# A change to a kernel

A Trainium2 kernel in raw Bass. Each change is traced through the code before it is run; then its result is given, and at the end why.

## The inputs

From the reference program:

~~~python
D_MODEL = 1024
BATCH = 1
SEQ = 256
DEPTH = 2
MEM_LEN = 256
XA_HEADS = 4
XA_HEAD_DIM = D_MODEL // XA_HEADS
D_FF = 256 * ((8 * D_MODEL // 3 + 255) // 256)
BRANCH_W = D_MODEL // 2
S5_GROUP = 16
S5_GROUPS = BRANCH_W // S5_GROUP
S5_STATE = 64
LRU_HEADS = 8
LRU_HEAD_DIM = BRANCH_W // LRU_HEADS
LRU_CONV = 4
LRU_C = 8.0
RW_HEAD_DIM = 64
RW_HEADS = BRANCH_W // RW_HEAD_DIM
RW_DECAY_RANK = 64
RW_A_RANK = 64
RW_GATE_RANK = 128
RW_COLS = 3 * BRANCH_W + RW_DECAY_RANK + RW_A_RANK + RW_GATE_RANK
N_BRANCH = 3
IN_COLS = BRANCH_W + 2 * BRANCH_W + RW_COLS + N_BRANCH * D_MODEL
IN_SPLITS = [BRANCH_W, 2 * BRANCH_W, 3 * BRANCH_W, 3 * BRANCH_W + RW_COLS]
RW_SPLITS = [BRANCH_W, 2 * BRANCH_W, 3 * BRANCH_W, 3 * BRANCH_W + RW_DECAY_RANK,
             3 * BRANCH_W + RW_DECAY_RANK + RW_A_RANK]
ALPHA = (2 * DEPTH) ** 0.25
BETA = (8 * DEPTH) ** -0.25
LN_EPS = 1e-5
RW_GN_EPS = 64e-5
kernel_name = "hybrid_s5_rglru_rwkv7_deepnorm_trunk"
~~~

The reference program's inputs, by name, type and shape:

~~~text
x: float32 [1, 256, 1024]
mem: float32 [1, 256, 1024]
ffn1_wg: float32 [2, 1024, 2816]
ffn1_wu: float32 [2, 1024, 2816]
ffn1_wd: float32 [2, 2816, 1024]
ln1_g: float32 [2, 1024]
ln1_b: float32 [2, 1024]
w_in: float32 [2, 1024, 6400]
s5_lam_re: float32 [2, 32, 64]
s5_lam_im: float32 [2, 32, 64]
s5_log_dt: float32 [2, 32]
s5_b_re: float32 [2, 32, 64, 16]
s5_b_im: float32 [2, 32, 64, 16]
s5_c_re: float32 [2, 32, 16, 64]
s5_c_im: float32 [2, 32, 16, 64]
s5_d: float32 [2, 512]
s5_glu_w1: float32 [2, 512, 1024]
s5_glu_w2: float32 [2, 512, 1024]
lru_conv_w: float32 [2, 4, 512]
lru_conv_b: float32 [2, 512]
lru_wa: float32 [2, 8, 64, 64]
lru_ba: float32 [2, 512]
lru_wx: float32 [2, 8, 64, 64]
lru_bx: float32 [2, 512]
lru_lambda: float32 [2, 512]
lru_w_out: float32 [2, 512, 1024]
rw_mu: float32 [2, 1792]
rw_w0: float32 [2, 512]
rw_w_up: float32 [2, 64, 512]
rw_a0: float32 [2, 512]
rw_a_up: float32 [2, 64, 512]
rw_g_up: float32 [2, 128, 512]
rw_k_k: float32 [2, 512]
rw_k_a: float32 [2, 512]
rw_r_k: float32 [2, 8, 64]
rw_ln_g: float32 [2, 512]
rw_ln_b: float32 [2, 512]
rw_w_out: float32 [2, 512, 1024]
mix_w_out: float32 [2, 1024, 1024]
ln2_g: float32 [2, 1024]
ln2_b: float32 [2, 1024]
xa_wq: float32 [2, 1024, 1024]
xa_wkv: float32 [2, 1024, 2048]
xa_wo: float32 [2, 1024, 1024]
ln3_g: float32 [2, 1024]
ln3_b: float32 [2, 1024]
ffn2_wg: float32 [2, 1024, 2816]
ffn2_wu: float32 [2, 1024, 2816]
ffn2_wd: float32 [2, 2816, 1024]
ln4_g: float32 [2, 1024]
ln4_b: float32 [2, 1024]
~~~

## The kernel

This version passes the check below. Parts that the changes do not touch are left out, as marked.

~~~python
from contextlib import ExitStack
import concourse.bass as bass
import numpy as np
from concourse import mybir
ALU = mybir.AluOpType
ACT = mybir.ActivationFunctionType
AX = mybir.AxisListType
F32 = mybir.dt.float32
F32R = mybir.dt.float32r
P = 128
D = 1024
T = 256
M = 256
L = 2
F = 2816
W = 512
NF = F // P
ND = D // P
# ... lines 19 to 33 left out
SPLIT = 3
# ... lines 35 to 46 left out
ROWS_B = [(f"ln{n}_{x}", ND) for n in range(4) for x in "gb"]
# ... lines 48 to 51 left out
    at, where = start, {}
# ... lines 53 to 56 left out
CCOL, NCONST = columns(CONST)
# ... lines 58 to 82 left out
def ffn_items(i):
    out = []
    for j in range(NF // 2):
        out += [(f"g{i}", j), (f"u{i}", j)]
        if i == 0 and j == 8:
            out.append(("cT", 0))
        if i == 0 and j == 1:
            out.append(("rowsT", 0))
        if j >= 1:
            out.append((f"d{i}", j - 1))
    return out + [(f"d{i}", NF // 2 - 1)]
def plan():
    zs = [("z", j) for j in (0, 1, 6, 7, 8, 9, 10, 11, 12, 2, 3, 4, 5)]
    mid = [("gate", j) for j in range(4)] + [("w1", 0), ("w2", 0), ("w1", 1), ("w2", 1)]
    mid += [("gate", j) for j in range(4, 8)] + [("lru", 0), ("lru", 1)] + [("gate", j) for j in range(8, 12)]
    mid += [("memT", 0)] + [("k", j) for j in range(4)] + [("v", 0), ("rw", 0), ("rw", 1), ("v", 1)]
    mid += [("mix", j) for j in range(4)] + [("v", 2), ("v", 3)]
# ... lines 100 to 110 stand in the diff
POOL_LO = [("g0", 0, 0), ("g1", 0, 0), ("z", 0, 0)]
SPLIT_AT = {}
LO_AT = {}
for _n, _x in enumerate(PIECES * L):
    if _x[0] not in PLAIN:
        _who = "pool" if _x in POOL_LO else "dve"
        SPLIT_AT[_n] = len(SPLIT_AT)
        LO_AT[_n] = (_who, sum(w == _who for w, _ in LO_AT.values()))
SPLITS = list(SPLIT_AT)
ROTA = [(x, b) for x in PLAN for b in range(BANKS_OF.get(x[0], 0))]
ROTA_AT = {x: n for n, x in enumerate(ROTA)}
ZORD = [x[1] for x in PLAN if x[0] == "z"]
def trunk(nc, io, consts, out):
    with ExitStack() as ctx:
        cursor = [(nc.sbuf_base + 63) // 32 * 32]
        def sb(name, n, dtype=F32):
            t = nc.alloc_sbuf_tensor_at(name, [P, n], dtype, offset=cursor[0])
            cursor[0] += 4 * n
            return t, cursor[0] - 4 * n
        def rounded(name, place, at, *dims):
            n = 1
            for d in dims:
                n *= d
            return view(nc.alloc_sbuf_tensor_at(name, [P, n], F32R, offset=place + 4 * at), 0, *dims)
        per_layer, layer = {}, [0]
        def sem(name, n=None):
            s = nc.alloc_semaphore(name)
            per_layer[s.name] = n
            return s
        def at(s, n):
            return s, layer[0] * per_layer[s.name] + n
        raw, raw_at = sb("ring_raw", RAW * PIECE)
# ... lines 143 to 149 stand in the diff
        reg_z, _ = sb("region_z", 4 * T + RWT * (T + 1) + 4 * (T + 3) + 4 * T + 6)
        work, w_at = sb("work", 10240)
        cst, _ = sb("constants", (NCONST + 7) // 8 * 8)
        pcol, _ = sb("param_columns", 2 * P)
        small, _ = sb("small", 512)
        wgate, _ = sb("lru_gate_weights", 2 * NW * P)
        ups, _ = sb("up_weights", 2 * W)
        bT, _ = sb("s5_b", 2 * NW * P)
        cT, _ = sb("s5_c", 2 * NW * P)
        def view(region, at, *dims):
            n = 1
            for d in dims:
                n *= d
            v = region[:, at:at + n]
            if len(dims) == 1:
                return v
            names = "abcd"[:len(dims)]
            return v.rearrange(f"p ({' '.join(names)}) -> p {' '.join(names)}",
                               **{x: d for x, d in zip(names[1:], dims[1:])})
# ... lines 169 to 171 left out
        def ccol(k):
            a = CCOL["cols"][0]
            return cst[:, a + k:a + k + 1]
        HALF_PI, TINY, GNE, NEG_HALF, LNE, ONE, ZERO = (ccol(k) for k in range(7))
        ident = const("ident")
        def pc(name, k=0, n=1):
            a = (PCOL_A if name in PCOL_A else PCOL_B)[name][0]
# ... lines 179 to 184 stand in the diff
        BK = view(reg_a, 4096, NW, NC, 2, C)
        attn_p = view(reg_a, 0, XH, NT, M)
        attn_pT = view(reg_a, 2048, XH, 2, T)
        oT = [rounded("oT_hi", a_at, 4096, ND, T), rounded("oT_lo", w_at, 8192, ND, T)]
        cosT = view(reg_r, 0, NS, H)
        sinT = view(reg_r, 2048, NS, H)
# ... lines 191 to 197 left out
        memT = [rounded("memT_hi", r_at, 0, ND, M), rounded("memT_lo", r_at, 2048, ND, M)]
        kmT = view(reg_r, 4096, ND, M)
# ... lines 200 to 233 left out
        sil = [view(work, 4096 + 512 * i, 512) for i in range(2)]
        htmp = [view(work, 5120 + 512 * i, 512) for i in range(2)]
        bt_tmp = [view(work, 8192 + 256 * i, NS, 16) for i in range(2)]
        c_tmp = [view(work, 8704 + 512 * i, NS, 32) for i in range(2)]
        xf = view(work, 6144, ND, T)
        qT = view(work, 4096, ND, T)
        merged_r = [rounded("merged_hi", w_at, 5120, ND, T), rounded("merged_lo", w_at, 7168, ND, T)]
# ... lines 241 to 264 left out
        u_, w_, w2_, pl = (small_cols(n, NW) for n in ("u", "w", "w2", "pl"))
# ... lines 266 to 270 left out
        banks = [ctx.enter_context(nc.psum_tensor(f"bank{b}", [P, 512], F32)) for b in range(4)]
        upper = ctx.enter_context(nc.psum_tensor("banks4to7", [P, 2048], F32))
# ... lines 273 to 279 left out
        def rota(kind, j, b=0):
            return ROTA_AT[((kind, j), b)] % 4
# ... lines 282 to 292 left out
        s_piece = sem("piece_multiplied", len(PIECES))
        s_hi = sem("weights_hi")
        s_lo = {"dve": sem("weights_lo_dve"), "pool": sem("weights_lo_pool")}
        s_hh = sem("hidden_hi", NF)
        s_hl = sem("hidden_lo", NF)
        s_xTp = sem("xT_lo_from_pool", 8)
        s_mh = sem("merged_hi", 4)
        s_ml = sem("merged_lo", 4)
        s_memTl = sem("memory_lo", 4)
        s_oh = sem("o_hi", 4)
        s_par = sem("parameters_loaded", 16 * N_PAR_DMA)
        s_raw = sem("s5_matrices_loaded", 16 * 13)
        s_lnw = sem("ln_weights_loaded", 128)
# ... lines 306 to 311 stand in the diff
        s_lnv = sem("ln_variance", 8)
        s_lnr = sem("ln_rstd", 8)
        s_lnb = sem("ln_bias", 4)
        s_lnc = sem("ln_second_tile_centred", 4)
        s_xha = sem("xT_hi_from_act", 8)
        s_xhd = sem("xT_hi_from_dve", 8)
# ... lines 318 to 408 left out
        s_sc = sem("scores", 4)
        s_mx = sem("score_max", 4)
        s_ex2 = sem("softmax_exp", 4)
        s_pn = sem("softmax_normalised", 4)
        s_pT = sem("p_turned", 4)
        s_pTe = sem("p_turned_evac", 4)
# ... lines 415 to 426 stand in the diff
                return s_bce, b + 1
            if kind == "bT":
                return s_bce, 2 + b + 1
            if kind == "k0":
                return s_bce, 7
            if kind == "s5o":
                return s_y5d, j + 1
            if kind == "memT":
# ... lines 435 to 439 left out
            if kind == "w2":
                return s_glu, 2 * j + b + 1
            if kind == "w1":
# ... lines 443 to 456 left out
        def source(l, kind, j, m):
            def rows(w, k0, nk, c0, n):
                part = w[l, bass.ds(k0 * P, nk * P), bass.ds(c0, n)]
                return part.rearrange("(k p) n -> p k n", p=P), nk, n
            if kind in PLAIN:
                w = {"w1": "s5_glu_w1", "w2": "s5_glu_w2", "lru": "lru_w_out", "rw": "rw_w_out"}[kind]
# ... lines 463 to 466 left out
            if kind == "v":
                return rows(io["xa_wkv"], ND // 2 * m, ND // 2, D + 256 * j, 256)
            w, c0 = {"g0": ("ffn1_wg", 0), "u0": ("ffn1_wu", 0), "g1": ("ffn2_wg", 0), "u1": ("ffn2_wu", 0),
                     "z": ("w_in", 0), "gate": ("w_in", GATE0), "k": ("xa_wkv", 0),
                     "q": ("xa_wq", 0)}[kind]
            return rows(io[w], 0, ND, j * 256 + (c0 + P * m), P)
        def slot(ring, i, nk, cols):
            return ring[:, i * PIECE:i * PIECE + nk * cols].rearrange("p (k n) -> p k n", k=nk)
        def number(kind, j, m, l=None):
            return (layer[0] if l is None else l) * len(PIECES) + INDEX[(kind, j, m)]
# ... lines 477 to 482 left out
        def hi_flat(f):
            return ring_hi[:, (f % SPLIT) * PIECE:(f % SPLIT + 1) * PIECE]
        def split_index(kind, j, m=1, ahead=0, l=None, further=True):
            i = min(SPLIT_AT[number(kind, j, m, l)] + ahead, len(SPLITS) - 1)
# ... lines 487 to 491 left out
        def done_chunk(eng, kind, j):
            eng.wait_ge(*at(s_piece, INDEX[(kind, j, 1)] + 1))
# ... lines 494 to 496 left out
            def mark(self, ins, s):
                ins.then_inc(s, 1)
                self.n[s.name] = self.n.get(s.name, 0) + 1
                return self.n[s.name]
            def then(self, ins, s=None):
                s = s or self.chain
                self.eng.wait_ge(s, self.mark(ins, s))
        block = ctx.enter_context(nc.Block())
        @block.sync
        def _(sp):
# ... lines 507 to 509 left out
            def parameters(l):
# ... lines 511 to 515 left out
                for name, (r0, n) in PCOL_A.items():
                    if name == "log_dt":
                        a = io["s5_log_dt"][l].rearrange("(s g) -> s g", g=2)
                        out.append((dt_raw[r0:r0 + n, :], a, s_par))
# ... lines 520 to 523 left out
                    elif name == "conv_w":
# ... lines 525 to 527 left out
                    out.append((prow[r0:r0 + n, 0, :], a, s_par))
                for name, (r0, n) in PCOL_B.items():
                    a = io[f"ln{int(name[2]) + 1}_{name[-1]}"][l]
                    out.append((prow[r0 - P:r0 - P + n, 1, :], a.rearrange("(n c) -> n c", c=P), s_par))
                assert len(out) == N_PAR_DMA
                for par in range(2):
                    for g, name in enumerate(("lru_wa", "lru_wx")):
                        out.append((view(wgate, 512 * g, NW, P)[C * par:C * par + C, :, C * par:C * par + C],
                                    io[name][l].rearrange("(t h) i j -> h i t j", h=2)[par], s_raw))
                for g, name in enumerate(("s5_b_re", "s5_b_im")):
                    for h in range(2):
                        out.append((b_raw[g][64 * h:64 * h + 64],
                                    io[name][l].rearrange("(s h) q c -> h q s c", h=2)[h], s_raw))
                for g, name in enumerate(("s5_c_re", "s5_c_im")):
                    out.append((c_raw[g], io[name][l].rearrange("(t g) c q -> (g c) t q", t=NW), s_raw))
                out.append((ups[0:C, 0:W], io["rw_w_up"][l], s_raw))
                out.append((ups[C:P, 0:W], io["rw_a_up"][l], s_raw))
                out.append((ups[:, W:2 * W], io["rw_g_up"][l], s_raw))
                return out
            def piece(l, n):
                kind, j, m = PIECES[n]
                n += l * len(PIECES)
                if n >= RAW:
                    sp.wait_ge(s_piece, n - RAW + 1)
                src, nk, cols = source(l, kind, j, m)
                sp.dma_start(slot(raw, n % RAW, nk, cols), src).then_inc(s_w[n % RAW], 16)
            for l in range(L):
                params = parameters(l)
                if l == 0:
# ... lines 557 to 561 left out
                    for n in range(RAW, len(PIECES)):
                        piece(0, n)
                        for dst, src, s in params[:13 if n < RAW + 2 else 4]:
                            sp.dma_start(dst, src).then_inc(s, 16)
                        del params[:13 if n < RAW + 2 else 4]
                else:
                    for n in range(len(PIECES)):
                        piece(l, n)
                        for dst, src, s in params[4 * n:4 * n + 4]:
                            sp.dma_start(dst, src).then_inc(s, 16)
# ... lines 572 to 576 left out
        def _(pe):
            mm = nc.tensor.matmul
            def claim(kind, j, b=0):
                r = ROTA_AT[((kind, j), b)]
                if r >= 4:
                    pe.wait_ge(*at(*released(*ROTA[r - 4])))
                elif layer[0]:
                    s, v = released(*max((x for x in ROTA if ROTA_AT[x] % 4 == r), key=ROTA_AT.get))
                    pe.wait_ge(*at(s, v - per_layer[s.name]))
                return banks[r % 4]
            def take(kind, j, m):
                n = number(kind, j, m)
                who, i = LO_AT[n]
                pe.wait_ge(s_lo[who], i + 1)
                _, nk, cols = source(0, kind, j, m)
                return [slot(ring_hi, SPLIT_AT[n] % SPLIT, nk, cols), slot(ring_lo, n % RAW, nk, cols)]
            def mm3(o, a, b, first, last, **kw):
                mm(o, a[0], b[0], start=first, stop=False, **kw)
                mm(o, a[0], b[1], start=False, stop=False, **kw)
                return mm(o, a[1], b[0], start=False, stop=last, **kw)
            def half_chunk(kind, j, m, src, ready=None):
                if kind in PLAIN:
                    n = number(kind, j, m)
                    loaded(pe, n)
                    w, o = slot(raw, n % RAW, NW, 256), claim(kind, j, m)
                    for c in range(2):
# ... lines 603 to 608 stand in the diff
                    o = banks[rota(kind, j)]
                    w = take(kind, j, m)
                    for i, k in enumerate(range(ND) if kind == "k" else (4, 5, 0, 1, 6, 7, 2, 3)):
                        if ready is not None and i % 2 == 0:
                            ready(k // 2)
                        last = mm3(o[:, m * T:(m + 1) * T], [x[:, k, :] for x in w], [x[:, k, :] for x in src],
# ... lines 615 to 623 stand in the diff
                            if n is None:
                                pe.wait_ge(s_preA if k < 4 else s_preD, k // 2 % 2 + 1)
                            elif k < 4:
                                pe.wait_ge(*at(s_xha, 2 * n + k // 2 + 1))
# ... lines 628 to 635 stand in the diff
                            if n is None:
                                pe.wait_ge(s_preX, i // 2 + 1)
                            elif k < 4:
# ... lines 639 to 645 stand in the diff
                half_chunk(kind, j, 0, src, ready)
                half_chunk(kind, j, 1, src)
            def token_piece(kind, j, m, src, first):
                w = take(kind, j, m)
                for t in range(NT):
                    for h in range(2):
                        last = mm3(banks[4 + 2 * t + h][:, :], [x[:, held(kind, j) + m, t * P:(t + 1) * P] for x in src],
                                   [x[:, 0, 512 * h:512 * (h + 1)] for x in w], first and m == 0, False)
                last.then_inc(s_piece, 1)
            def by_token(kind, j, src, first, last_chunk):
                if last_chunk:
                    return token_last(kind, j, src)
                for m in range(2):
                    token_piece(kind, j, m, src, first)
            def token_last(kind, j, src):
                ws = [take(kind, j, m) for m in range(2)]
                for t in range(NT):
                    for h in range(2):
                        for m, w in enumerate(ws):
                            last = mm3(banks[4 + 2 * t + h][:, :], [x[:, held(kind, j) + m, t * P:(t + 1) * P] for x in src],
                                       [x[:, 0, 512 * h:512 * (h + 1)] for x in w], False, m == 1)
                            if t == 1 and h == 1:
                                last.then_inc(s_piece, 1)
                            elif m == 1:
                                last.then_inc(s_acc, 1)
            def ffn(i):
                for kind, j in ffn_items(i):
                    if kind[0] in "gu":
                        if kind == "g0" and j == 0 and layer[0] == 0:
                            first_chunk(kind, j, None)
                            pe.wait_ge(s_cst, 16)
                        elif kind[0] == "g" and j == 0:
                            first_chunk(kind, j, 2 if i else -1)
                        else:
                            by_channel(kind, j, xT)
                    elif kind == "cT":
                        turn_bc("cT", (0, 1))
                    elif kind == "rowsT":
                        o = claim("rowsT", 0)
# ... lines 685 to 689 left out
                    else:
                        if j == 0 and (i or layer[0]):
                            pe.wait_ge(*at(s_lny, 3 * NT * i))
                        pe.wait_ge(*at(s_hl, i * (NF // 2) + j + 1))
                        by_token(kind, j, hT, j == 0, j == NF // 2 - 1)
            def ln_turn(n, between=None):
# ... lines 696 to 700 left out
                for d in range(ND):
# ... lines 702 to 711 left out
            def turn_bc(kind, bs):
                for b in bs:
                    o, src = claim(kind, 0, b), (c_bd if kind == "cT" else b_bd)[b]
                    pe.wait_ge(*at(s_p3, b + 1 + (2 if kind == "bT" else 0)))
                    for t in range(NW):
                        last = nc.tensor.transpose(o[:, t * P:(t + 1) * P], src[:, t, :], ident)
                    last.then_inc(s_bcT, 1)
            def s5_k0():
                o = claim("k0", 0)
                for t in range(NW):
                    for i in range(2):
                        for q in range(4):
                            c = slice(32 * q, 32 * q + 32)
                            last = mm(o[c, 32 * t:32 * t + 32], b_bd[i][:, t, c], view(cT, 512 * i, NW, P)[:, t, c],
                                      start=(t == 0 and i == 0), stop=(i == 1), skip_group_check=True)
# ... lines 727 to 736 left out
            for i in range(15):
                mm(banks[1][:, 0:P], ident, ident, start=True, stop=True)
            for l in range(L):
                layer[0] = l
                ffn(0)
                turn_bc("bT", (0, 1))
                ln_turn(0, lambda: turn_bc("bT", (2, 3)))
                zq = list(ZORD)
                def z_chunk():
                    if len(zq) == len(ZORD):
                        first_chunk("z", zq.pop(0), 0)
                    else:
                        by_channel("z", zq.pop(0), xT)
                def s5_in(t):
# ... lines 751 to 756 left out
                    for i in range(2):
                        for j, w in enumerate((bT1, bT)):
                            for q in range(4):
                                r = slice(32 * q, 32 * q + 32)
                                last = mm(banks[4 + q][:, H * i:H * i + H], view(w, 512 * i, NW, P)[r, t, :],
# ... lines 762 to 764 left out
                def s5_out(t):
# ... lines 766 to 769 left out
                    o = claim("s5o", t)[:, 0:T].rearrange("p (j k) -> p j k", j=2)
                    def term(j, at_k, n, w, c, i, stop=False):
                        for q in range(4):
                            r = slice(32 * q, 32 * q + 32)
                            last = mm(o[r, j, at_k:at_k + n], w[:, t, r], s5n[t % 2][q % 2][:, c, q // 2, i, 0:n],
                                      start=False, stop=stop, skip_group_check=True)
                        return last
                    for q in range(4):
                        r = slice(32 * q, 32 * q + 32)
                        mm(o[r, 0, :], k0T[r, t, :], zu2[r, t, :, 0], start=True, stop=False, skip_group_check=True)
                    for j in range(2):
                        at_k, n = (1, H - 1) if j == 0 else (0, H)
                        cr, ci = (view((cT1, cT)[j], 512 * i, NW, P) for i in range(2))
# ... lines 783 to 945 left out
                for i in range(5):
# ... lines 947 to 955 left out
                    kind, j, src = fill[i]
# ... lines 957 to 975 left out
                for c in range(NC):
# ... lines 977 to 1009 left out
                    for h in range(8):
# ... lines 1011 to 1014 left out
                        last = mm(o, SV[:, c, h, :], G[:, 2 * q + par, C:P], start=(t == 0), stop=(c == 0),
                                  skip_group_check=True)
                    if c >= 1:
                        for h in range(8):
                            t, par = h // 2, h % 2
                            r = slice(C * par, C * par + C)
                            last = mm(banks[5 - par][r, 256 + t * C:256 + (t + 1) * C], S0[c % 2][r, t, :],
                                      AR[r, t, c, 1, :], start=False, stop=True, skip_group_check=True)
                    last.then_inc(s_y, 1)
                pe.wait_ge(*at(s_memld, 16))
                os = [claim("memT", 0, b) for b in range(4)]
                for b in range(4):
                    for d in (2 * b, 2 * b + 1):
                        for t in range(2):
                            last = nc.tensor.transpose(os[b][:, (d % 2) * M + t * P:(d % 2) * M + (t + 1) * P],
# ... lines 1030 to 1032 left out
                for h in range(2):
                    last = mm(banks[4 + h][:, :], const("heads"), yT[:, 2 * h:2 * h + 2, :], start=True, stop=True)
                last.then_inc(s_mean, 1)
                def memory_values(j):
                    o = claim("v", j)
                    for m in range(2):
                        w = take("v", j, m)
                        for t in range(2):
                            for k in range(ND // 2):
                                last = mm3(o[:, t * 256:(t + 1) * 256],
                                           [x[:, ND // 2 * m + k, t * P:(t + 1) * P] for x in memT],
                                           [x[:, k, :] for x in w], m == 0 and t == 0 and k == 0,
                                           m == 1 and k == ND // 2 - 1, skip_group_check=True)
                        last.then_inc(s_piece, 1)
                by_channel("k", 0, memT, lambda b: pe.wait_ge(*at(s_memTl, b + 1)))
                pe.wait_ge(*at(s_ysq, 1))
                for h in range(2):
                    last = mm(banks[6 + h][:, :], const("heads"), wk[1][:, 2 * h:2 * h + 2, :], start=True, stop=True)
                last.then_inc(s_var, 1)
                for j in range(1, 4):
                    by_channel("k", j, memT)
# ... lines 1054 to 1065 left out
                def scores(h):
# ... lines 1067 to 1069 left out
                    o = claim("attn", h)
                    for t in range(NT):
                        for d in range(2):
                            last = mm(o[:, t * M:(t + 1) * M], qT[:, 2 * h + d, t * P:(t + 1) * P],
                                      kmT[:, 2 * h + d, :], start=(d == 0), stop=(d == 1))
                    last.then_inc(s_sc, 1)
                def turn_p(h):
                    pe.wait_ge(*at(s_pn, h + 1))
                    for t in range(NT):
                        for m in range(2):
                            last = nc.tensor.transpose(banks[rota("attn", h)][:, m * T + t * P:m * T + (t + 1) * P],
                                                       attn_p[:, h, t, m * P:(m + 1) * P], ident)
                    last.then_inc(s_pT, 1)
                def values(h):
                    pe.wait_ge(*at(s_pTe, h + 1))
                    for d in range(2):
                        for m in range(2):
                            last = mm(banks[rota("attn", h)][:, d * T:(d + 1) * T], vm[:, m, (2 * h + d) * P:(2 * h + d + 1) * P],
# ... lines 1088 to 1090 left out
                by_channel("q", 1, xT)
                scores(0)
                by_channel("q", 2, xT)
                scores(1)
                by_channel("q", 3, xT)
# ... lines 1096 to 1121 left out
        def _(act):
            st = Steps(act, c_act)
            def f(o, i, func, **kw):
                return nc.scalar.activation(o, i, func, **kw)
            hi_at = [0]
            def hi_to(kind, j, m=1, ahead=0, l=None, further=True):
                while hi_at[0] <= split_index(kind, j, m, ahead, l, further):
                    i = hi_at[0]
                    if i >= SPLIT:
                        act.wait_ge(s_piece, SPLITS[i - SPLIT] + 1)
                    loaded(act, SPLITS[i])
                    st.mark(f(hi_flat(i), raw_flat(SPLITS[i]), ACT.Copy), s_hi)
                    hi_at[0] += 1
# ... lines 1135 to 1143 left out
            def ln(n):
                def affine(o, b):
                    for d in (2 * b, 2 * b + 1):
                        ins = f(o[:, d, :], bank(4 + b, 2, T)[:, d % 2, :], ACT.Identity, scale=pc(f"ln{n}_g", d),
                                bias=pc(f"ln{n}_b", d))
                    return ins
                for b in range(2):
                    act.wait_ge(*at(s_lnT, 5 * n + 4 + b))
                    st.mark(affine(xT[0], b), s_xha)
# ... lines 1153 to 1163 stand in the diff
                if j >= HELD:
                    done_chunk(act, f"d{i}", j - HELD)
                at_j = held("d", j)
                st.mark(f(hT[0][:, at_j:at_j + 2, :].rearrange("p a t -> p (a t)"), htmp[j % 2], ACT.Copy), s_hh)
            def rotation(q, *piece):
                act.wait_ge(*at(s_rot, 4 * q + 1))
# ... lines 1170 to 1174 left out
            for b in range(2):
                act.wait_ge(s_preT, 3 + b)
                f(xT[0][:, 2 * b:2 * b + 2, :], bank(4 + b, 2, T), ACT.Copy).then_inc(s_preA, 1)
            for l in range(L):
                layer[0] = l
# ... lines 1180 to 1192 left out
                def prep_evac(kind, bs):
                    for b in bs:
                        o = banks[rota(kind, 0, b)][:, :]
                        act.wait_ge(*at(s_bcT, b + 1 + (2 if kind == "bT" else 0)))
                        if kind == "bT":
                            ins = f(view(bT if b < 2 else bT1, 512 * (b % 2), 512), o, ACT.Copy)
                        else:
                            ins = f(view(cT, 512 * b, 512), o, ACT.Copy, scale=-1.0 if b else 1.0)
# ... lines 1201 to 1203 left out
                steps = {2: [prep1], 4: [prep2, prep3], 5: [lambda: rotation(0, "u0", 5, 0)],
                         7: [lambda: rotation(1, "u0", 7, 0)], 9: [lambda: prep_evac("cT", (0, 1))]}
                for j in range(NF // 2):
                    if j in steps:
                        hi_to("g0", j)
# ... lines 1209 to 1212 left out
                def ln_weights(n):
                    if n or layer[0]:
# ... lines 1215 to 1218 left out
                    for k, x in enumerate("gb"):
                        act.dma_start(lnbc[:, k, :], io[f"ln{n + 1}_{x}"][l].unsqueeze(0).to_broadcast([P, D]))\
# ... lines 1221 to 1224 left out
                prep_evac("bT", (0, 1))
# ... lines 1226 to 1228 left out
                prep_evac("bT", (2, 3))
# ... lines 1230 to 1234 left out
                for j in ZORD:
                    hi_to("z", j, ahead=1)
                    done_chunk(act, "z", j)
                    func = ACT.Gelu_apprx_tanh if j in (4, 5) else ACT.Copy
                    st.mark(f(dst[j], bank(rota("z", j), 2, T), func), s_z)
# ... lines 1240 to 1243 left out
                    if j == ZORD[0]:
                        act.wait_ge(*at(s_k0, 1))
                        st.mark(f(k0T.rearrange("p t c -> p (t c)"), banks[rota("k0", 0)][:, 0:P], ACT.Copy), s_bce)
# ... lines 1247 to 1254 left out
                def gate_evac(j):
                    done_chunk(act, "gate", j)
                    if j >= 4:
                        act.wait_ge(*at(s_m, j - 3))
                    st.mark(f(gates[:, 2 * (j % 4):2 * (j % 4) + 2, :], bank(rota("gate", j), 2, T), ACT.Sigmoid),
# ... lines 1260 to 1280 left out
                def glu_sigmoid(j):
                    for b in range(2):
                        act.wait_ge(*at(s_piece, INDEX[("w2", j, b)] + 1))
                        if j:
                            act.wait_ge(*at(s_m, b + 1))
                        st.mark(f(glu[:, 2 * b:2 * b + 2, :], bank(rota("w2", j, b), 2, T), ACT.Sigmoid), s_glu)
# ... lines 1287 to 1392 left out
                def softmax_exp(h):
                    act.wait_ge(*at(s_mx, h + 1))
                    for t in range(NT):
                        k = NT * h + t
                        ins = f(attn_p[:, h, t, :], banks[rota("attn", h)][:, t * M:(t + 1) * M], ACT.Exp, bias=nmax[:, k:k + 1],
                                scale=1.0 / 16.0, accum_out=rsum[:, k:k + 1])
                    st.mark(ins, s_ex2)
                def q_evac(j):
                    done_chunk(act, "q", j)
                    st.mark(f(qT[:, 2 * j:2 * j + 2, :], bank(rota("q", j), 2, T), ACT.Copy), s_q)
                def p_evac(h):
                    act.wait_ge(*at(s_pT, h + 1))
                    st.mark(f(attn_pT[:, h, :, :], bank(rota("attn", h), 2, T), ACT.Copy), s_pTe)
                def o_hi(h):
                    act.wait_ge(*at(s_o, h + 1))
                    st.mark(f(oT[0][:, 2 * h:2 * h + 2, :], bank(rota("attn", h), 2, T), ACT.Copy), s_oh)
# ... lines 1409 to 1435 left out
                hi_to("g1", 0, 0, further=False)
                normalise(2, 0)
                hi_to("g1", 0, 1, further=False)
                normalise(2, 1)
                ln(2)
                for j in range(NF // 2):
# ... lines 1442 to 1444 left out
                hi_to("d1", NF // 2 - 1, further=False)
                if l + 1 < L:
                    hi_to("g0", 0, 0, l=l + 1, further=False)
                    normalise(3, 0)
                    hi_to("g0", 0, 1, l=l + 1, further=False)
# ... lines 1450 to 1454 left out
        def _(dve):
# ... lines 1456 to 1459 left out
            def lo_to(kind, j, m=1, ahead=0, l=None, further=True):
                while lo_at[0] <= split_index(kind, j, m, ahead, l, further):
                    i = lo_at[0]
                    if LO_AT[SPLITS[i]][0] == "dve":
                        dve.wait_ge(s_hi, i + 1)
                        n = SPLITS[i]
                        st.mark(tt(lo_flat(n), raw_flat(n), hi_flat(i), ALU.subtract), s_lo["dve"])
                    lo_at[0] += 1
            def ln(n, kind, j, scale, after, within=(), between=(), halfway=()):
                if n or layer[0]:
                    dve.wait_ge(*at(s_xg, max(4 * n - 2, 0)))
                for t in range(NT):
                    for h in range(2):
                        if t == 0 or h == 0:
                            dve.wait_ge(*at(s_acc, 3 * n + 2 * t + h + 1))
                        else:
                            done_chunk(dve, kind, j)
# ... lines 1477 to 1488 left out
                if not (n == 3 and layer[0] == L - 1):
# ... lines 1490 to 1494 left out
                if n == 3 and layer[0] == L - 1:
# ... lines 1496 to 1506 left out
                for b in range(2, 4):
                    dve.wait_ge(*at(s_lnT, 5 * n + b))
                    st.mark(affine(xT[0], b), s_xhd)
                for piece in after:
                    lo_to(*piece, further=False)
                for b in range(2, 4):
                    sl = slice(2 * b, 2 * b + 2)
# ... lines 1514 to 1525 stand in the diff
            for b in (2, 3, 0, 1):
                if b >= 2:
                    dve.wait_ge(s_preD, b - 1)
                else:
                    dve.wait_ge(s_preA, b + 1)
                sl = slice(2 * b, 2 * b + 2)
                tt(xT[1][:, sl, :], bank(4 + b, 2, T), xT[0][:, sl, :], ALU.subtract).then_inc(s_preX, 1)
            def prep():
                dve.wait_ge(*at(s_rowsT, 1))
                o = banks[rota("rowsT", 0)]
# ... lines 1536 to 1539 left out
            def prep_a():
# ... lines 1541 to 1550 left out
                lo_to("g0", 3)
# ... lines 1552 to 1560 left out
                lo_to("u0", 3, 0)
# ... lines 1562 to 1566 left out
            def prep_b():
# ... lines 1568 to 1575 left out
                lo_to("u0", 5)
# ... lines 1577 to 1599 left out
            def rotation_angle(q):
# ... lines 1601 to 1604 left out
                lo_to("g0", j)
                st.then(ts(rot[1], rot[0], MAGIC, None, ALU.add))
                st.then(ts(rot[1], rot[1], MAGIC, None, ALU.subtract))
                lo_to("u0", j, 0)
                st.then(tt(rot[0], rot[0], rot[1], ALU.subtract), s_rot)
                lo_to("u0", j, 1, further=False)
# ... lines 1611 to 1619 left out
            for l in range(L):
                layer[0] = l
                for j in range(NF // 2):
                    lo_to("g0", j, 0)
# ... lines 1624 to 1629 left out
                    if j in (5, 7):
                        rotation_combine((j - 5) // 2, ("g0", j), ("u0", j, 0))
# ... lines 1632 to 1634 left out
                    if j == 5:
                        lo_to("g0", 6, 0)
                        prep_c()
                lo_to("d0", NF // 2 - 1, further=False)
                ln(0, "d0", NF // 2 - 1, 0.5 / ALPHA, [("z", ZORD[0])])
                def s5_half(t, b, piece):
                    sl = slice(4 * t + b, 4 * t + b + 3, 2)
                    cs, sn = (x[:, sl, :].unsqueeze(2).to_broadcast([P, 2, 2, H]) for x in (cosT, sinT))
                    src = upper[:, :].rearrange("p (h b c) -> p h b c", h=2, b=2)[:, :, b, 0:T]\
                        .rearrange("p h (i k) -> p h i k", i=2)
                    dve.wait_ge(*at(s_bu, 2 * t + b + 1))
                    tt(s5m[:, 0], src, cs, ALU.mult)
                    st.then(tt(s5m[:, 1], src, sn, ALU.mult), s_fwd)
# ... lines 1648 to 1864 left out
                for c in range(NC):
# ... lines 1866 to 1870 left out
                    if c < NC - 1:
                        dve.wait_ge(*at(s_Sn, c + 1))
                        pcb = pC[:, :, c:c + 1].to_broadcast([P, NW, C])
                        src, new = bank(7, 2, NW, C)[:, 0], S0[(c + 1) % 2]
# ... lines 1875 to 1975 left out
        def _(pool):
# ... lines 1977 to 2005 left out
            def piece_lo(kind, j, m, l=None):
                n = number(kind, j, m, l)
                i = SPLIT_AT[n]
                pool.wait_ge(s_hi, i + 1)
                st.then(tt(lo_flat(n), raw_flat(n), hi_flat(i), ALU.subtract), s_lo["pool"])
            def hidden_lo(i, j):
                pool.wait_ge(*at(s_hh, i * (NF // 2) + j + 1))
                at_j = held("d", j)
                hi, lo = (x[:, at_j:at_j + 2, :].rearrange("p a t -> p (a t)") for x in hT)
# ... lines 2015 to 2093 left out
~~~

## The check

Each version is built for the chip and then run in the instruction-level simulator with its race detector on. The run must end, and the outputs must be finite and agree with the reference within bounds. A version can fail by a data race, a semaphore race, a deadlock, NaN or inf, wrong values, a read of memory that it has not written, or a refusal by the build. The simulator fills memory that was never written with NaN and refuses most reads of bytes that still belong to an earlier tile.

## Change 1, to the kernel above

~~~diff
--- before.py
+++ after.py
@@ -100,11 +100,11 @@
     zs = [zs[0], ("k0", 0)] + zs[1:6] + [("s5o", 0)] + zs[6:8] + [("s5o", 1)] + zs[8:10] + [("s5o", 2)] + zs[10:] + [("s5o", 3)]
     out = ffn_items(0) + [("bT", 0)] + zs + mid + [("q", j) for j in range(4)] + [("attn", h) for h in range(XH)]
     return out + [("wo", j) for j in range(4)] + ffn_items(1)
-BANKS_OF = {"rowsT": 1, "memT": 4, "cT": 2, "bT": 4, "k0": 1, "s5o": 1, "g0": 1, "u0": 1, "g1": 1, "u1": 1, "z": 1, "gate": 1, "w1": 2, "w2": 2,
+BANKS_OF = {"rowsT": 1, "memT": 4, "cT": 2, "bT": 4, "k0": 1, "s5o": 1, "g0": 2, "u0": 2, "g1": 2, "u1": 2, "z": 1, "gate": 1, "w1": 2, "w2": 2,
             "lru": 2, "rw": 2, "k": 1, "v": 1, "q": 1, "attn": 1}
 NOT_WEIGHTS = ("attn", "rowsT", "cT", "bT", "k0", "s5o", "memT")
 PLAN = plan()
-FFN_KINDS = "gud"
+WIDE = ("g0", "u0", "g1", "u1")
 PIECES = [(kind, j, m) for kind, j in PLAN if kind not in NOT_WEIGHTS for m in range(2)]
 INDEX = {x: n for n, x in enumerate(PIECES)}
 PLAIN = ("w1", "w2", "lru", "rw")
@@ -143,7 +143,7 @@
         ring_lo = nc.alloc_sbuf_tensor_at("ring_lo", [P, RAW * PIECE], F32R, offset=raw_at)
         ring_hi, _ = sb("ring_hi", SPLIT * PIECE, F32R)
         xtok_t, _ = sb("x_tok", NT * D)
-        xTh_t, _ = sb("xT_hi", ND * T, F32R)
+        xTh_t, xT_at = sb("xT_hi", ND * T, F32R)
         xTl_t, _ = sb("xT_lo", ND * T, F32R)
         reg_a, a_at = sb("region_a", 6144)
         reg_r, r_at = sb("region_r", 8192)
@@ -179,6 +179,7 @@
             return pcol[:, a + k:a + k + n]
         xtok = view(xtok_t, 0, NT, D)
         xT = [view(xTh_t, 0, ND, T), view(xTl_t, 0, ND, T)]
+        xT_both = rounded("xT_hi_and_lo", xT_at, 0, 2, ND, T)
         hT = [rounded("hT_hi", a_at, 0, 2 * HELD, T), rounded("hT_lo", w_at, 6144, 2 * HELD, T)]
         gates = view(reg_a, 0, ND, T)
         merged = view(reg_a, 2048, ND, T)
@@ -306,6 +307,7 @@
         s_memld = sem("memory_loaded", 16)
         s_rowsT = sem("parameter_rows_turned", 1)
         s_pcol = sem("parameter_columns", 1)
+        s_sum = sem("ffn_halves_added", 4 * NF)
         s_silu = sem("silu_done", NF)
         s_h = sem("hidden_done", NF)
         s_lny = sem("ln_residual_read", 8)
@@ -415,12 +417,12 @@
         s_o = sem("o_product", 4)
         s_oe = sem("o_evac", 4)
         c_act, c_dve, c_pool = sem("act_chain"), sem("dve_chain"), sem("pool_chain")
+        def sum_count(kind, j, m):
+            return 4 * (int(kind[1]) * (NF // 2) + j) + (2 if kind[0] == "u" else 0) + m + 1
         def released(item, b):
             kind, j = item
-            if kind in ("g0", "u0"):
-                return s_h, j + 1
-            if kind in ("g1", "u1"):
-                return s_h, NF // 2 + j + 1
+            if kind in WIDE:
+                return s_sum, sum_count(kind, j, b)
             if kind == "rowsT":
                 return s_pcol, 1
             if kind == "cT":
@@ -603,6 +605,17 @@
                         for k in range(NW):
                             last = mm(o[:, c * T:(c + 1) * T], w[:, k, c * P:(c + 1) * P], src[:, k, :],
                                       start=(k == 0), stop=(k == NW - 1))
+                elif kind in WIDE:
+                    n, o = number(kind, j, m), claim(kind, j, m)
+                    pe.wait_ge(s_hi, SPLIT_AT[n] + 1)
+                    hi = slot(ring_hi, SPLIT_AT[n] % SPLIT, ND, P)
+                    both = o[:, :].rearrange("p (a t) -> p a t", a=2)
+                    for k in range(ND):
+                        mm(both, hi[:, k, :], xT_both[:, :, k, :], start=(k == 0), stop=(k == ND - 1), skip_group_check=True)
+                    lo = take(kind, j, m)[1]
+                    for k in range(ND):
+                        last = mm(o[:, 0:T], lo[:, k, :], src[0][:, k, :], start=False, stop=(k == ND - 1),
+                                  skip_group_check=True)
                 else:
                     if m == 0:
                         claim(kind, j)
@@ -615,9 +628,12 @@
                                    i == 0, i == ND - 1)
                 last.then_inc(s_piece, 1)
             def first_chunk(kind, j, n):
-                o, order = claim(kind, j), (4, 5, 6, 7, 0, 1, 2, 3)
-                ws = []
+                order, wide = (4, 5, 6, 7, 0, 1, 2, 3), kind in WIDE
+                ws, os = [], []
                 for m in range(2):
+                    if wide or m == 0:
+                        o = claim(kind, j, m)
+                    os.append((o[:, 0:T], o[:, T:2 * T]) if wide else (o[:, m * T:(m + 1) * T],) * 2)
                     ws.append(take(kind, j, m))
                     for i, k in enumerate(order):
                         if m == 0 and i % 2 == 0:
@@ -628,8 +644,8 @@
                             else:
                                 pe.wait_ge(*at(s_xhd, 2 * n + k // 2 - 1))
                         for w in ws[m]:
-                            mm(o[:, m * T:(m + 1) * T], w[:, k, :], xT[0][:, k, :], start=(m == 0 and i == 0 and w is ws[0][0]),
-                               stop=False, skip_group_check=True)
+                            mm(os[m][0], w[:, k, :], xT[0][:, k, :], start=((wide or m == 0) and i == 0 and w is ws[m][0]),
+                               stop=(wide and i == ND - 1 and w is ws[m][1]), skip_group_check=True)
                 for m in range(2):
                     for i, k in enumerate(order):
                         if m == 0 and i % 2 == 0:
@@ -639,7 +655,7 @@
                                 pe.wait_ge(*at(s_xTp, 2 * n + k // 2 + 1))
                             else:
                                 pe.wait_ge(*at(s_xTd, 2 * n + k // 2 - 1))
-                        last = mm(o[:, m * T:(m + 1) * T], ws[m][0][:, k, :], xT[1][:, k, :], start=False,
+                        last = mm(os[m][1], ws[m][0][:, k, :], xT[1][:, k, :], start=False,
                                   stop=(i == ND - 1), skip_group_check=True)
                     last.then_inc(s_piece, 1)
             def by_channel(kind, j, src, ready=None):
@@ -1153,11 +1169,9 @@
                 for b in range(2):
                     st.mark(affine(xf, b), s_xTa)
             def silu(i, j):
-                hi_to(f"u{i}", j, 0)
-                done_chunk(act, f"g{i}", j)
-                if layer[0] or i * (NF // 2) + j >= 2:
-                    act.wait_ge(*at(s_h, i * (NF // 2) + j - 1))
-                st.mark(f(sil[j % 2], banks[rota(f"g{i}", j)][:, :], ACT.Silu), s_silu)
+                hi_to(f"u{i}", j, 1, ahead=1, further=False)
+                act.wait_ge(*at(s_sum, sum_count(f"g{i}", j, 1)))
+                st.mark(f(sil[j % 2], sil[j % 2], ACT.Silu), s_silu)
             def hidden_hi(i, j):
                 hi_to(f"u{i}", j, 1, ahead=2)
                 act.wait_ge(*at(s_h, i * (NF // 2) + j + 1))
@@ -1514,12 +1528,27 @@
                     st.then(affine(xf, b))
                     st.mark(tt(xT[1][:, sl, :], xf[:, sl, :], xT[0][:, sl, :], ALU.subtract), s_xTd)
             def hidden(i, j):
-                lo_to(f"u{i}", j, 1, 1)
-                dve.wait_ge(*at(s_silu, i * (NF // 2) + j + 1))
+                def add_halves(kind, m, o):
+                    dve.wait_ge(*at(s_piece, INDEX[(kind, j, m)] + 1))
+                    x = banks[rota(kind, j, m)]
+                    ins = v.tensor_reduce(o[:, m * T:(m + 1) * T], x.rearrange("p (a t) -> p t a", a=2), AX.X, ALU.add)
+                    if kind[0] == "g" or m == 0:
+                        return st.mark(ins, s_sum)
+                    st.then(ins, s_sum)
+                g, u = f"g{i}", f"u{i}"
+                lo_to(u, j, 1, further=False)
+                if layer[0] or i * (NF // 2) + j >= 2:
+                    dve.wait_ge(*at(s_h, i * (NF // 2) + j - 1))
+                add_halves(g, 0, sil[j % 2])
+                add_halves(g, 1, sil[j % 2])
+                lo_to(u, j, 1, 1, further=False)
                 if layer[0] or i * (NF // 2) + j >= 2:
                     dve.wait_ge(*at(s_hl, i * (NF // 2) + j - 1))
-                done_chunk(dve, f"u{i}", j)
-                st.mark(tt(htmp[j % 2], sil[j % 2], banks[rota(f"u{i}", j)][:, :], ALU.mult), s_h)
+                add_halves(u, 0, htmp[j % 2])
+                lo_to(u, j, 1, 2, further=False)
+                add_halves(u, 1, htmp[j % 2])
+                dve.wait_ge(*at(s_silu, i * (NF // 2) + j + 1))
+                st.mark(tt(htmp[j % 2], sil[j % 2], htmp[j % 2], ALU.mult), s_h)
             for b in (2, 3):
                 dve.wait_ge(s_preT, b - 1)
                 v.tensor_copy(xT[0][:, 2 * b:2 * b + 2, :], bank(4 + b, 2, T)).then_inc(s_preD, 1)
~~~

### Trace

1. Hunks in order.
 - `BANKS_OF` gives g0, u0, g1, u1 two rotating banks each. `WIDE` replaces `FFN_KINDS`.
 - `xT_at` is kept and `xT_both` is laid over xT_hi and xT_lo.
 - `s_sum` is new, 4*NF per layer. `released` uses it for wide kinds through `sum_count`.
 - `half_chunk` gets a wide branch, and `first_chunk` uses one bank per half.
 - `silu` works in place on `sil`, waits on `s_sum`, and splits weights further ahead.
 - `hidden` adds the two halves of each bank into `sil` or `htmp`, then multiplies.

2. Does `xT_both` cover both tensors? xT_hi is 2048 floats at `xT_at`, and `sb` advances by 4*n, so xT_lo begins at `xT_at + 8192`. `rounded(..., xT_at, 0, 2, ND, T)` spans 4096 floats, so index a=1 is xT_lo. The operand `xT_both[:, :, k, :]` is [128, 2, 256] with a step of 2048 elements inside the partition. Its dtype is F32R, as for both writers. `view` is defined before the call.

3. Operand limits. The wide product has 512 moving columns and writes 512 fp32 words, exactly one 2 KiB bank, which the Trainium skill gives as the limit. `token_piece` already multiplies 512 columns of F32R.

4. Arithmetic and PSUM bits in `half_chunk`. At k=0 `start=True` clears the bank's bits and writes columns 0..511: left hi*x_hi, right hi*x_lo. After k=7, eight lo products accumulate on columns 0..255 with `start=False`; their bits are set, so they add. Left plus right equals the three terms of `mm3`.

5. `first_chunk`, wide. m=0 starts on its bank's left half with `w is ws[0][0]`, and m=1 starts on its own bank with `w is ws[1][0]`. The second pass writes `os[m][1]`, the right half, without start. Those bits were cleared by that bank's start, so k=4 overwrites and the other seven add. Nothing restarts the bank between the passes. For z, only m=0 claims and starts, so it is unchanged.

6. Readiness of the split operand. The wide branch waits `s_hi >= SPLIT_AT[n] + 1` before reading hi, and `take` waits for lo before reading it. The hi slot is reused by i+3 only after `s_piece`, which the last lo product increments. For xT_lo, the first g chunk goes through `first_chunk`, whose second pass waits on s_preX, or on s_xTp and its partners. Later chunks follow on PE.

7. Rotation. Layer entries 0..3 are g0_0 and u0_0, 4..7 are j=1, rowsT is 8, and g2 begins at 9. At r=4 `claim` waits for entry 0: `s_sum` 1. rowsT waits for entry 4: `sum_count("g0",1,0)` = 5. j=8 occupies 33..36, cT 37..38, j=9 39..42, j=10 43..46, bT 47..50. bT waits for 43..46, counts 41..44. The last u1 half gives 4*21+2+1+1 = 88, equal to 4*NF with NF=22. Layer 1's first claims subtract 88 and find the right count. The warm-up in banks[1] precedes bank 1's first use on the same engine, and matmuls complete in program order.

8. Does u2 half 1 (r=12) hang on rowsT (r=8), one trip earlier than before? It waits for `s_pcol`, so DVE must run `prep()` before `hidden(0,2)`. The calling line is left out. ACT schedules `prep1` at j=2, ahead of `silu(0,2)`, which suggests that the columns are due by then, but the printed lines do not settle it. This stays a residual risk.
 cT is entries 37 and 38; u9 halves 0 and 1 (41, 42) wait for their evacuation. ACT's step 9 runs `prep_evac` before silu 9, and PE's `turn_bc` comes before g9, so that wait ends.

9. Weight-split cycle, middle trip j=6. Pieces run g6_0, g6_1, u6_0, u6_1, d5_0, d5_1. ACT `silu` first splits through d5_0, whose slot needs g6_1 multiplied. PE needs lo of g6_1, and DVE does `lo_to(u,6,1)` before any sum. The hi of u6_1 needs g6_0, whose bank was freed by the sum of g5_0 or an earlier occupant. DVE then sums g6. `lo_to(u,j,1,1)` asks for d5_0, already split before ACT waits on `s_sum`. ACT runs silu, and `hidden_hi` splits d5_1, which needs only u6_0 multiplied. DVE sums u6_0, forms lo of d5_1, then sums u6_1. No wait in this loop closes on itself, taking `hidden_hi(i,j)` to follow `silu(i,j)`; those loop lines are left out.
 Trip j=0: one ahead is g1_0, needing g0_1; two ahead is g1_1, needing u0_0. Both are satisfiable. Last trip j=10: the two ahead are d9_0 and d9_1, as in the middle.

10. Other DVE callers, such as `prep_b` with `lo_to("u0", 5)`, use default `further`. If that reached d4_1 before the g5 sums, ACT would be held at `s_sum`. The body of `split_index` is left out, so this cannot be decided.

11. Buffer `sil[j%2]`. DVE waits `s_h` at j-1, meaning product j-2 finished; that product had waited for silu j-2. ACT waits count 4j+2, so both DVE writes are complete before its in-place read. The product waits `s_silu`. For the removed ACT waits, `s_sum` implies the g pieces, and the DVE wait replaces the one on `s_h`.

12. Buffer `htmp[j%2]`. DVE waits `s_hl` at j-1, so pool has read j-2, and pool itself waited for `s_hh`. The u half 1 sum uses `st.then`, and DVE completes in queue order, so both halves are visible to the product. This matters because consecutive DVE instructions give no read-after-write safety by themselves. At i=1, j=0 the sum follows a g1 piece, far behind the d0 pieces that used `hT` of the earlier pass.

13. The reductions. `x.rearrange("p (a t) -> p t a", a=2)` gives [128,256,2] and reduces along the free dimension, with one PSUM input and fp32 output in SBUF. That is legal for VectorE. Each waits for that half's own `s_piece`. PE's next writes go to other banks until `claim` sees the sum, so no bank is shared in time. `s_sum` has one incrementing engine.

14. `FFN_KINDS` disappears. No printed line reads it; a left-out one might.

15. Weighing. The riskiest new access is DVE reading a half's bank and writing `sil` in place of ACT. It is closed by `dve.wait_ge(*at(s_piece, INDEX[(kind, j, m)] + 1))`, the `s_h` wait, and `released` returning `s_sum`. The arithmetic and semaphore totals agree. The remaining danger is a deadlock through the unseen placement of `prep()` or reach of `further`. The forecast is that the version will pass.

Verdict before the run: it passes the check (chance of passing: 77 in 100).

### Result

The version read memory that it had not written, or went out of bounds.

~~~text
RuntimeError: Attempt to read data for sbuf tensor xT_hi_and_lo_66 (id: 23) accessed memory that's potentially conflicting with
  - xT_hi_53 (line 127, 
~~~

## Trying a fix

The message names a read through `xT_hi_and_lo_66` whose bytes conflict with `xT_hi_53`, the tensor allocated at line 127; it is cut there, and `xT_lo` is likely the next entry. The change's `xT_both = rounded("xT_hi_and_lo", xT_at, 0, 2, ND, T)` allocates a third tensor over both. The printed writers of the split input all go through `xT[0]` or `xT[1]`, so the new tensor is never written and its bytes belong to the others. The first wide `half_chunk`, u0 at j=0, reads it. Step 2 checked the offset, span and dtype, not under which name the bytes had been written. A repair that keeps the one wide operand must make writers and readers share one allocation; renaming readers alone cannot, since that operand spans both tensors. Other printed overlays, such as `hT`, are written through their own names.

~~~diff
--- before.py
+++ after.py
@@ -144,6 +144,6 @@
         ring_hi, _ = sb("ring_hi", SPLIT * PIECE, F32R)
         xtok_t, _ = sb("x_tok", NT * D)
-        xTh_t, xT_at = sb("xT_hi", ND * T, F32R)
-        xTl_t, _ = sb("xT_lo", ND * T, F32R)
+        xTb_t, _ = sb("xT_hi_and_lo", 2 * ND * T, F32R)
+        xTh_t, xTl_t = xTb_t[:, 0:ND * T], xTb_t[:, ND * T:2 * ND * T]
         reg_a, a_at = sb("region_a", 6144)
         reg_r, r_at = sb("region_r", 8192)
@@ -180,5 +180,5 @@
         xtok = view(xtok_t, 0, NT, D)
         xT = [view(xTh_t, 0, ND, T), view(xTl_t, 0, ND, T)]
-        xT_both = rounded("xT_hi_and_lo", xT_at, 0, 2, ND, T)
+        xT_both = view(xTb_t, 0, 2, ND, T)
         hT = [rounded("hT_hi", a_at, 0, 2 * HELD, T), rounded("hT_lo", w_at, 6144, 2 * HELD, T)]
         gates = view(reg_a, 0, ND, T)
~~~

One allocation of 4096 floats replaces two of 2048 at the same place, so later offsets and the space total stay. Both halves and `xT_both` become views of it, and the wide read finds bytes written under its own tensor. `view` now slices a slice, as printed code does elsewhere. The main risk is a fault hidden until now: a wait cycle between `s_sum` and the weight splits, through the unprinted `further` rule or the place of `prep()`. Chance of passing: 72 in 100.

The patched version passed the check.

The pass confirms that sharing one allocation removes the refusal, and no wait cycle showed in the simulator; the patched version was not run on a chip. The two hunks are one edit, since the first removes `xT_at` and the second needs `xTb_t`. By the printed code the patch only quiets the check: the operands keep their addresses, dtype and waits, and only the tensor that owns the bytes differs, now one for writers and readers. It gives up no overlap and no part of the change, and the printed lines show no other place to mend.

## Why change 1 failed

The rule that decides the case is the check's own: the simulator refuses most reads of bytes that still belong to an earlier tile. Before the change, PE read the split input through `xT[0]` and `xT[1]`, the same two tensors that its printed writers used.

A chip would likely be unharmed by this fault. By the code, the failing alias names exactly the bytes written, in the same dtype, and the PE waits guarding them are the same in the failed and the patched version.

The trace in hindsight. Step 2 stopped short. It tested `rounded("xT_hi_and_lo", xT_at, 0, 2, ND, T)` for offset, span and dtype, all correctly, but did not ask under which name the bytes had been written.

The printed writers answer that: `f(xT[0][:, 2 * b:2 * b + 2, :], ...)`, `v.tensor_copy(xT[0][...], ...)` and `tt(xT[1][:, sl, :], ...)`. The sole printed use of `xT_both` is the matmul read, and the check's own text gave the rule against such a read.

Step 6 repeated the gap by proving only that the values were ready in time. Step 15 named the DVE bank reads as the riskiest access and passed over the one operand with a new tensor name. The doubts about `prep()` and `further` named no fault; the patched version leaves those lines alone, and its pass shows no deadlock in the simulator. The recounted bank positions and `s_sum` totals hold.

To carry over. When a change adds a second allocation over live bytes, find, for each read through that new tensor, a write of the same bytes made through it, with no write through the older tensor in between; for most reads matching address, dtype and semaphores do not satisfy this checker, while views of one allocation do.
